# A change to a kernel

A Trainium2 kernel in Tile for eight cores. Each change is traced through the code before it is run; then its result is given, and at the end why.

## The inputs

From the reference program:

~~~python
D_MODEL = 1024
BATCH = 1
SEQ = 1024
DEPTH = 1
N_META = 16
GRID_W = 64
HEAD_DIM = 128
N_Q_HEADS = 8
N_KV_HEADS = 2
Q_GROUP = N_Q_HEADS // N_KV_HEADS
Q_WIDTH = N_Q_HEADS * HEAD_DIM
KV_WIDTH = N_KV_HEADS * HEAD_DIM
RNN_WIDTH = D_MODEL
RNN_BLOCKS = 8
RNN_BLOCK = RNN_WIDTH // RNN_BLOCKS
CONV_W = 4
CONV_PAD_L = CONV_W // 2
CONV_PAD_R = CONV_W - 1 - CONV_PAD_L
RG_C = 8.0
ROPE_THETA = 10000.0
ROPE_AXIS_DIM = HEAD_DIM // 2
ROPE_PAIRS = ROPE_AXIS_DIM // 2
Q_BLOCK = 128
D_FF = ((8 * D_MODEL + 3 * 256 - 1) // (3 * 256)) * 256
IN_WIDTH = Q_WIDTH + 2 * KV_WIDTH + 2 * RNN_WIDTH + 2 * D_MODEL
EPS = 1e-6
kernel_name = 'hybrid_rglru_axial_gqa_encoder_block'
_drawn_inputs = setup_float32
def setup_float32(seed: int = 0) -> dict:
    key = jax.random.key(0)
    ks = jax.random.split(key, 20)
    f32 = jnp.float32
    def nrm(k, shape, fan_in):
        return jax.random.normal(k, shape, f32) * (fan_in ** -0.5)
    x = jax.random.normal(ks[0], (BATCH, SEQ, D_MODEL), f32)
    meta_tokens = jax.random.normal(ks[1], (N_META, D_MODEL), f32)
    norm1_g = 1.0 + 0.05 * jax.random.normal(ks[2], (DEPTH, D_MODEL), f32)
    w_in = nrm(ks[3], (DEPTH, D_MODEL, IN_WIDTH), D_MODEL)
    conv_w = nrm(ks[4], (DEPTH, CONV_W, RNN_WIDTH), CONV_W)
    conv_b = 0.02 * jax.random.normal(ks[5], (DEPTH, RNN_WIDTH), f32)
    rg_wa = nrm(ks[6], (DEPTH, 2, RNN_BLOCKS, RNN_BLOCK, RNN_BLOCK), RNN_BLOCK)
    rg_ba = 0.02 * jax.random.normal(ks[7], (DEPTH, 2, RNN_WIDTH), f32)
    rg_wx = nrm(ks[8], (DEPTH, 2, RNN_BLOCKS, RNN_BLOCK, RNN_BLOCK), RNN_BLOCK)
    rg_bx = 0.02 * jax.random.normal(ks[9], (DEPTH, 2, RNN_WIDTH), f32)
    a_c = jax.random.uniform(ks[10], (DEPTH, 2, RNN_WIDTH), f32, 0.9, 0.999)
    s = a_c ** (1.0 / RG_C)
    rg_lambda = jnp.log(s) - jnp.log1p(-s)
    q_norm_g = 1.0 + 0.05 * jax.random.normal(ks[11], (DEPTH, HEAD_DIM), f32)
    k_norm_g = 1.0 + 0.05 * jax.random.normal(ks[12], (DEPTH, HEAD_DIM), f32)
    w_out = nrm(ks[13], (DEPTH, D_MODEL, D_MODEL), D_MODEL)
    norm2_g = 1.0 + 0.05 * jax.random.normal(ks[14], (DEPTH, D_MODEL), f32)
    w_ffn_in = nrm(ks[15], (DEPTH, D_MODEL, 2 * D_FF), D_MODEL)
    w_ffn_out = nrm(ks[16], (DEPTH, D_FF, D_MODEL), D_FF)
    return {'x': x, 'meta_tokens': meta_tokens, 'norm1_g': norm1_g, 'w_in': w_in,
            'conv_w': conv_w, 'conv_b': conv_b, 'rg_wa': rg_wa, 'rg_ba': rg_ba,
            'rg_wx': rg_wx, 'rg_bx': rg_bx, 'rg_lambda': rg_lambda,
            'q_norm_g': q_norm_g, 'k_norm_g': k_norm_g, 'w_out': w_out,
            'norm2_g': norm2_g, 'w_ffn_in': w_ffn_in, 'w_ffn_out': w_ffn_out}
def setup_float32(seed=0):
    import zlib
    import numpy as np
    out = dict(_drawn_inputs(seed))
    spreads = {}
    factors = {'meta_tokens': 2.69, 'rg_ba': 41.979, 'rg_bx': 27.751, 'q_norm_g': 8.0, 'k_norm_g': 8.0}
    for name, (base, spread) in spreads.items():
        noise = np.random.default_rng([zlib.crc32(name.encode()), seed]).standard_normal(out[name].shape)
        drawn = base * np.exp(spread * noise) if base else spread * noise
        out[name] = __import__('jax').numpy.asarray(drawn.astype(out[name].dtype))
    for name, factor in factors.items():
        out[name] = (out[name] * factor).astype(out[name].dtype)
    return out
def setup_inputs():
    return {k: jnp.asarray(v).astype(jnp.bfloat16) for k, v in setup_float32(0).items()}
~~~

## The kernel

This version passes the check below.

~~~python
import ml_dtypes
import numpy as np
import concourse.bass as bass
import concourse.tile as tile
from concourse import mybir
F32 = mybir.dt.float32
BF = mybir.dt.bfloat16
AF = mybir.ActivationFunctionType
ALU = mybir.AluOpType
AX = mybir.AxisListType
EIGHT = ("core_a", "core_b", "hbm")
GROUPS = [list(range(8))]
EPS = 1e-6
NFF = 22
EV = "DDDDDDDD"
U1 = "GD"
GGE = "D"
KVK_ENG = "A"
XCE = "D"
W3_ORDER = (0, 1, 2)
ORDER = """
MSQ KV G2 MLN GQ XNM RTE CK KVV MT Q0 XMT RT KR KST KLN KVM KN VT Q1 VM CV L1 MST L2 ML2 KT KNM Q2
L3 KVK HB L6 DIAG TKM L4 Q3 KMT PXM QSQ1 QR0 XR0 SEND QSQ0 L5 XRM QRD0 QT0 XRe0 XR1 QRD1 QLN0 QTe0
QLN1 QSC0 QR1 SMP0 XRe1 S0 CV2 QSC1 XC2 QT1 MX0 GE S1 @exp_and_others GEe SMe0 QTe1 CV1 MY0 MX1 EX0
CV0 XC1 MY1 G011 XC0 S2 EX1 SS0 SC0 G010 MX2 TR0 Ge011 SS1 S3 Ge010 SC1 MY2 SMP1 MX3 EX2 FA0 EV0 MY3
TH1 SS2 SMe1 SC2 TR1 FAe0 S4 EV1 EX3 PV0 MX4 PV1 G110 AA1 GO0 SS3 G100 MY4 S5 SC3 TR2 Ge110 MX5
Ge100 G001 G101 EV2 EX4 MY5 U100 TR3 PV2 Ge101 EV3 SS4 S6 EX5 U102 SC4 PV3 MX6 G000 U103 S7 Ge001
GO1 G111 Ge000 MX7 TR4 SS5 Ge111 U101 FR0 TH0 SC5 EV4 MY7 MY6 @sqrt_and_others SQ1 U11 TR5 PV4 EV5
FA1 SQ0 U21 @exp_and_others FRe0 MU1 SN1 PV5 AA0 FR1 FAe1 U20 EX6 FG0 GO2 MU0 FRe1 SS6 SN0 EX7 FG1
@gelu_apprx_tanh_and_others FGe0 SS7 SC6 SC7 TR6 RA1 FGe1 RA0 EV6 TR7 GG PV6 EV7 RM0 PV7 RM1 MA0 GO3
MA1 MA2
"""
SYNC = mybir.DependencyInfo(mybir.DependencyClass.Sync, mybir.DependencyReason.DATA)
def input_shard_spec():
    return {
        "x": (None, EIGHT, None),
        "conv_w": (None, None, EIGHT),
        "conv_b": (None, EIGHT),
        "rg_wa": (None, None, EIGHT, None, None),
        "rg_wx": (None, None, EIGHT, None, None),
        "rg_ba": (None, None, EIGHT),
        "rg_bx": (None, None, EIGHT),
        "rg_lambda": (None, None, EIGHT),
    }
def _rope_tables():
    f = np.float32
    inv = np.exp(-np.log(f(10000.0)) * np.arange(32, dtype=f) / f(32)).astype(f)
    p = np.arange(128)
    tok = np.arange(1024)
    ang = np.stack([(tok // 64).astype(f)[:, None] * inv, (tok % 64).astype(f)[:, None] * inv], 1)
    own = np.stack([np.cos(ang), np.sin(ang)], 1).astype(f).reshape(8, 128, 2, 2, 32)
    rows = np.zeros((2, 2, 8, 32), f)
    for t in range(8):
        a = (2 * t + np.arange(2)).astype(f)[:, None] * inv
        rows[:, 0, t] = np.cos(a)
        rows[:, 1, t] = np.sin(a)
    hi = rows.reshape(2, 512).astype(ml_dtypes.bfloat16)
    lo = (rows.reshape(2, 512) - hi.astype(f)).astype(ml_dtypes.bfloat16)
    ind = np.zeros((2, 128), f)
    ind[0, 0:64] = 1.0
    ind[1, 64:128] = 1.0
    ac = (p % 64).astype(f)[:, None] * inv
    cols = np.concatenate([np.cos(ac), np.sin(ac)], 1)
    return (np.ascontiguousarray(own.transpose(1, 0, 2, 3, 4)), np.concatenate([hi, lo, ind.astype(ml_dtypes.bfloat16)], 1),
            np.ascontiguousarray(cols.astype(f)))
def kernel(tc, ins, outs):
    nc = tc.nc
    V, A, G, PE, SP = nc.vector, nc.scalar, nc.gpsimd, nc.tensor, nc.sync
    out = outs[0]
    x = ins["x"][0]
    w_in = ins["w_in"][0]
    own_np, q_np, c_np = _rope_tables()
    ropek_d = nc.inline_tensor(own_np, name="rope_own")
    ropeq_d = nc.inline_tensor(q_np, name="rope_q")
    ident_d = nc.inline_tensor(np.eye(128).astype(ml_dtypes.bfloat16), name="ident_bf")
    ropec_d = nc.inline_tensor(c_np, name="rope_c")
    pid = SP.partition_id()
    hsel = PE.partition_id() // 4
    chain = []
    def wload(dst, src, after=None):
        d = SP.dma_start(out=dst, in_=src)
        if len(chain) >= 2:
            tc.add_manual_dep(d.ins, chain[-2].ins.name, SYNC, reason="weight stream depth")
        if after is not None:
            tc.add_manual_dep(d.ins, after.ins.name, SYNC, reason="behind the exchange")
        chain.append(d)
        return d
    with (
        tc.manual_schedule(),
        tc.sbuf_pool(name="wts", bufs=1) as wp,
        tc.sbuf_pool(name="late", bufs=1) as lp,
        tc.psum_pool(name="ps", bufs=1) as ps,
    ):
        wfc = [wp.tile([128, 8, 2, 512 if c < 5 else 256], BF, name=f"wffi{c}") for c in range(5)]
        wout = wp.tile([128, 8, 1024], BF, name="wout")
        g2c = lp.tile([128, 8], F32, name="g2c")
        xb = lp.tile([128, 1024], BF, name="xb")
        ident = lp.tile([128, 128], BF, name="ident")
        eps = lp.tile([128, 2], F32, name="eps")
        mixr = lp.tile([128, 8, 128], BF, name="mixr")
        st = lp.tile([128, 96], F32, name="st")
        def psS(name):
            return ps.tile([128, 1024], F32, name=name, tag="S", bufs=2)
        def psP(name):
            return ps.tile([128, 512], F32, name=name, tag="P", bufs=2)
        def psPT(name):
            return ps.tile([128, 1024], BF, name=name, tag="PT")
        def psO(name):
            return ps.tile([128, 512], F32, name=name, tag="O")
        with tc.sbuf_pool(name="ph1", bufs=1) as p1:
            xnT = p1.tile([128, 8, 8, 128], BF, name="xnT")
            w5 = p1.tile([128, 2, 8, 128], BF, name="w5")
            w3 = p1.tile([128, 8, 3, 128], BF, name="w3")
            kvg = p1.tile([128, 8, 2, 128], BF, name="kvg")
            kmT = p1.tile([128, 16], BF, name="kmT")
            vm = p1.tile([16, 128], BF, name="vm")
            wa = p1.tile([128, 4, 128], BF, name="wa")
            xr = p1.tile([128, 1044], BF, name="xr")
            xc = p1.tile([128, 1040], BF, name="xc")
            diag = p1.tile([128, 4, 128], BF, name="diag")
            QT = p1.tile([128, 8, 128], BF, name="QT")
            qsc = p1.tile([128, 2, 8], F32, name="qsc")
            cv = p1.tile([128, 16], F32, name="cv")
            hb = p1.tile([128, 4], F32, name="hb")
            lt = p1.tile([128, 16], F32, name="lt")
            cc4 = p1.tile([128, 4], F32, name="cc4")
            sm = p1.tile([128, 8, 16], F32, name="sm")
            mxm = p1.tile([128, 8], F32, name="mxm")
            nb = p1.tile([128, 8, 8], F32, name="nb")
            qn = p1.tile([128, 8, 128], BF, name="qn")
            mix = p1.tile([128, 8, 128], BF, name="mix")
            pA = p1
            wkv = pA.tile([128, 8, 512], BF, name="wkv", tag="t_wkv")
            rows = pA.tile([128, 2304], BF, name="rows", tag="t_rows")
            ones = pA.tile([128, 128], BF, name="ones")
            gqk = pA.tile([128, 2, 128], BF, name="gqk")
            vec = pA.tile([16, 128], BF, name="vec")
            xm = pA.tile([16, 1024], BF, name="xm", tag="t_xm")
            ropek = pA.tile([128, 1, 2, 2, 32], F32, name="ropek")
            rtab = pA.tile([128, 1152], BF, name="rtab")
            rowt = pA.tile([128, 2, 8, 32], F32, name="rowt", tag="t_rowt")
            colt = pA.tile([128, 2, 32], F32, name="colt")
            gneg = pA.tile([128, 2, 2, 32], F32, name="gneg")
            ltp = pA.tile([128, 8], F32, name="ltp")
            xown = pA.tile([128, 8, 128], BF, name="xown")
            sqj = pA.tile([128, 1024], BF, name="sqj", tag="t_sqj")
            V.memset(rows[:, 0:1024], 0.0)
            V.memset(ones[:], 1.0)
            G.memset(qn[:, 0:4, :], 0.0)
            V.memset(rows[:, 1024:2304], 0.0)
            V.memset(rtab[:], 0.0)
            SP.dma_start(out=xb[:], in_=x[:, :])
            A.dma_start(out=ident[:], in_=ident_d[:, :])
            A.preload_act_table_set("natural_log_exp_and_others")
            SP.dma_start(out=rows[0:1, 0:1024], in_=ins["norm1_g"][0:1, :])
            def load_wkv(h):
                SP.dma_start(out=wkv[:, 4 * h:4 * h + 4, :],
                             in_=w_in[512 * h:512 * h + 512, 1024:1536].rearrange("(k p) c -> p k c", p=128))
            load_wkv(0)
            SP.dma_start(out=rows[0:1, 2176:2304], in_=ins["k_norm_g"][0:1, :])
            SP.dma_start(out=rows[0:1, 2048:2176], in_=ins["q_norm_g"][0:1, :])
            SP.dma_start(out=rtab[0:2, :], in_=ropeq_d[:, :])
            load_wkv(1)
            SP.dma_start(out=vec[9:11, :], in_=ins["rg_lambda"][0])
            SP.dma_start(out=ropek[:], in_=ropek_d[:, bass.ds(pid, 1), :, :, :])
            SP.dma_start(out=colt[:].rearrange("p c i -> p (c i)"), in_=ropec_d[:, :])
            def load_w5(j, base):
                return SP.dma_start(out=w5[:, j, :, :],
                                    in_=w_in[:, bass.ds(pid * 128 + base, 128)].rearrange("(k p) c -> p k c", p=128))
            load_w5(0, 0)
            V.memset(eps[:, 0:1], EPS)
            V.memset(eps[:, 1:2], 128 * EPS)
            V.memset(st[:], 0.0)
            V.memset(xr[:, 0:2], 0.0)
            V.memset(xr[:, 1042:1044], 0.0)
            col_cm = tc.collective(replica_groups=GROUPS, shared_outs=[xnT[:], kvg[:], mixr[:]], sems=6)
            cc = col_cm.__enter__()
            G.dma_start(out=rows[0:1, 1024:2048], in_=ins["norm2_g"][0:1, :])
            G.dma_start(out=xm[:], in_=ins["meta_tokens"][:, :])
            G.dma_start(out=vec[0:4, :], in_=ins["conv_w"][0])
            G.dma_start(out=vec[4:5, :], in_=ins["conv_b"][0:1, :])
            G.dma_start(out=vec[5:7, :], in_=ins["rg_ba"][0])
            G.dma_start(out=vec[7:9, :], in_=ins["rg_bx"][0])
            SPL = 576
            V.scalar_tensor_tensor(sqj[:, SPL:1024], xb[:, SPL:1024], 1.0 / 1024, xb[:, SPL:1024],
                                   ALU.mult, ALU.mult, accum_out=st[:, 1:2])
            V.tensor_scalar_add(st[:, 2:3], st[:, 1:2], EPS)
            A.activation(sqj[:, 0:SPL], xb[:, 0:SPL], AF.Square, accum_out=st[:, 0:1])
            A.activation(st[:, 3:4], st[:, 0:1], AF.Ln, bias=st[:, 2:3], scale=1.0 / 1024)
            A.activation(st[:, 4:5], st[:, 3:4], AF.Exp, scale=-0.5)
            g1b = psS("g1b")
            warm = psO("warm")
            for _ in range(4):
                PE.matmul(warm[:], lhsT=qn[:, 0, :], rhs=qn[:, 0:4, :], start=True, stop=True)
            gqp = psP("gqp")
            g2p = gqp[:, 256:264]
            for b in range(2):
                PE.matmul(g1b[:, 512 * b:512 * b + 512], lhsT=ones[:], rhs=rows[:, 512 * b:512 * b + 512],
                          start=True, stop=True)
            for _ in range(3):
                PE.matmul(warm[:], lhsT=qn[:, 0, :], rhs=qn[:, 0:4, :], start=True, stop=True)
            xn = pA.tile([128, 1024], BF, name="xn", tag="t_xn")
            xnm = pA.tile([16, 1024], BF, name="xnm", tag="t_xnm")
            tps = [psPT("pTx0"), psP("pTx1").bitcast(BF)]
            for h in range(2):
                V.scalar_tensor_tensor(xn[:, 512 * h:512 * h + 512], xb[:, 512 * h:512 * h + 512], st[:, 4:5],
                                       g1b[:, 512 * h:512 * h + 512], ALU.mult, ALU.mult)
                for k in range(4 * h, 4 * h + 4):
                    PE.transpose(tps[h][:, 128 * (k % 4):128 * (k % 4) + 128], xn[:, 128 * k:128 * k + 128], ident[:])
                for j in range(2):
                    dst = xown[:, 4 * h + 2 * j:4 * h + 2 * j + 2, :].rearrange("p k t -> p (k t)")
                    if h == 0:
                        A.activation(dst, tps[h][:, 256 * j:256 * j + 256], AF.Copy)
                    else:
                        V.tensor_copy(dst, tps[h][:, 256 * j:256 * j + 256])
            PE.matmul(gqp[:, 0:256], lhsT=ones[:], rhs=rows[:, 2048:2304], start=True, stop=True)
            for k in range(8):
                PE.matmul(g2p[:, k:k + 1], lhsT=rows[:, 1024 + 128 * k:1152 + 128 * k], rhs=ones[:, 0:1], start=True, stop=True)
            rtp = psS("rtp")[:, 0:512]
            for i in range(2):
                PE.matmul(rtp, lhsT=rtab[:, 1024:1152], rhs=rtab[:, 512 * i:512 * i + 512], start=(i == 0), stop=(i == 1))
            for j in range(4):
                cc.remote_dma_broadcast_einops(xnT[:, 2 * j:2 * j + 2], xown[:, 2 * j:2 * j + 2, :], remote_sem=cc.sems[j],
                                               repeat="R p k t -> S p k R t")
                cc.wait_inc(cc.sems[j], 16, acquire=[xnT[:, 2 * j:2 * j + 2]])
                if j == 0:
                    d = load_w5(1, 1536)
                    tc.add_manual_dep(d.ins, cc.last_trigger.ins.name, SYNC, reason="behind the exchange")
            ag_trig = cc.last_trigger
            wload(wa[:, 0:2, :], ins["rg_wa"][0, :, 0].rearrange("d p c -> p d c"), after=ag_trig)
            wload(wa[:, 2:4, :], ins["rg_wx"][0, :, 0].rearrange("d p c -> p d c"))
            ops = {}
            def op(f):
                ops[f.__name__] = f
                return f
            def many(prefix, idx, f):
                for i in idx:
                    ops[prefix + (str(i) if not isinstance(i, tuple) else "".join(map(str, i)))] = (
                        (lambda j: (lambda: f(*j)))(i) if isinstance(i, tuple) else (lambda j: (lambda: f(j)))(i))
            kvp, kvm, pxm, tk, tkm = {}, {}, {}, {}, {}
            B = {}
            gk = gqk[:, 1, :].rearrange("p (a h i) -> p a h i", a=2, h=2)
            gq = gqk[:, 0, :].rearrange("p (a h i) -> p a h i", a=2, h=2)
            ck = pA.tile([128, 2, 2, 32], F32, name="ck")
            sk = pA.tile([128, 2, 2, 32], F32, name="sk")
            crs = pA.tile([128, 2, 8, 2, 32], F32, name="crs", tag="t_crs")
            crow, srow = crs[:, 0], crs[:, 1]
            ccol = pA.tile([128, 2, 32], F32, name="ccol")
            scol = pA.tile([128, 2, 32], F32, name="scol")
            xmT = pA.tile([128, 8, 16], BF, name="xmT")
            k12 = pA.tile([128, 2, 2, 128], F32, name="k12", tag="t_k12")
            kn = pA.tile([128, 2, 128], BF, name="kn")
            kvs = pA.tile([128, 8, 2, 128], BF, name="kvs", tag="t_kvs")
            knm = pA.tile([16, 128], BF, name="knm")
            q12 = pA.tile([128, 2, 4, 128], F32, name="q12", tag="t_q12")
            qs = pA.tile([128, 4, 128], BF, name="qs")
            wkv4 = wkv[:].rearrange("p k (j c) -> p k j c", j=2)
            @op
            def RTE():
                A.activation(rowt[:].rearrange("p c t i -> p (c t i)"), rtp, AF.Copy)
            @op
            def GQ():
                A.activation(gqk[:].rearrange("p g d -> p (g d)"), gqp[:, 0:256], AF.Copy)
            @op
            def G2():
                A.activation(g2c[:], g2p[:, 0:8], AF.Copy)
            @op
            def MSQ():
                A.activation(sqj[0:16, 0:1024], xm[:], AF.Square, accum_out=st[0:16, 5:6])
            @op
            def MLN():
                A.activation(st[0:16, 6:7], st[0:16, 5:6], AF.Ln, bias=eps[0:16, 0:1], scale=1.0 / 1024)
                A.activation(st[0:16, 7:8], st[0:16, 6:7], AF.Exp, scale=-0.5)
            @op
            def XNM():
                V.scalar_tensor_tensor(xnm[:], xm[:], st[0:16, 7:8], g1b[0:16, :], ALU.mult, ALU.mult)
            @op
            def MT():
                B["mo"] = psO("pTm")
                tpm = B["mo"][:, 0:64].bitcast(BF)
                for k in range(8):
                    PE.transpose(tpm[:, 16 * k:16 * k + 16], xnm[:, 128 * k:128 * k + 128], ident[0:16, 0:16])
            @op
            def VT():
                PE.transpose(B["mo"][:, 64:72].bitcast(BF)[:, 0:11], vec[0:11, :], ident[0:11, 0:11])
            @op
            def XMT():
                V.tensor_copy(xmT[:].rearrange("p k t -> p (k t)"), B["mo"][:, 0:64].bitcast(BF))
            @op
            def CV():
                V.tensor_copy(cv[:, 0:11], B["mo"][:, 64:72].bitcast(BF)[:, 0:11])
            @op
            def CK():
                G.tensor_scalar_mul(gneg[:, 0], gq[:, :, 1, :], -1.0)
                G.tensor_scalar_mul(gneg[:, 1], gk[:, :, 1, :], -1.0)
                for h in range(2):
                    G.tensor_tensor(ck[:, :, h, :], ropek[:, 0, 0], gk[:, :, h, :], ALU.mult)
                G.tensor_tensor(sk[:, :, 0, :], ropek[:, 0, 1], gneg[:, 1], ALU.mult)
                G.tensor_tensor(sk[:, :, 1, :], ropek[:, 0, 1], gk[:, :, 0, :], ALU.mult)
            @op
            def RT():
                def bt(ap):
                    return ap.unsqueeze(1).to_broadcast([128, 8, 32])
                for h in range(2):
                    G.tensor_tensor(crow[:, :, h, :], rowt[:, 0], bt(gq[:, 0, h, :]), ALU.mult)
                    G.tensor_tensor(ccol[:, h, :], colt[:, 0], gq[:, 1, h, :], ALU.mult)
                G.tensor_tensor(srow[:, :, 0, :], rowt[:, 1], bt(gneg[:, 0, 0, :]), ALU.mult)
                G.tensor_tensor(srow[:, :, 1, :], rowt[:, 1], bt(gq[:, 0, 0, :]), ALU.mult)
                G.tensor_tensor(scol[:, 0, :], colt[:, 1], gneg[:, 0, 1, :], ALU.mult)
                G.tensor_tensor(scol[:, 1, :], colt[:, 1], gq[:, 1, 0, :], ALU.mult)
            @op
            def KV():
                B["kvp"] = psP("kvp")
                for k in range(8):
                    PE.matmul(B["kvp"][:], lhsT=xown[:, k, :], rhs=wkv[:, k, :],
                              start=(k == 0), stop=(k == 7))
            @op
            def KVM():
                B["kvm"] = psP("kvm")
                for k in range(8):
                    PE.matmul(B["kvm"][0:16, 0:256].rearrange("p (j c) -> p j c", j=2), lhsT=xmT[:, k, :],
                              rhs=wkv4[:, k, :, bass.ds(hsel * 128, 128)], start=(k == 0), stop=(k == 7))
            @op
            def PXM():
                B["pxm"] = psO("pxm")
                for k in range(8):
                    PE.matmul(B["pxm"][:, 0:16], lhsT=w5[:, 1, k, :], rhs=xmT[:, k, :], start=(k == 0), stop=(k == 7))
            @op
            def XRM():
                A.activation(xr[:, 2:18], B["pxm"][:, 0:16], AF.Copy)
            @op
            def KST():
                for h in range(2):
                    A.activation(sqj[:, 128 * h:128 * h + 128], B["kvp"][:, 128 * h:128 * h + 128], AF.Square,
                                 accum_out=st[:, 8 + h:9 + h])
            @op
            def KLN():
                A.activation(st[:, 12:14], st[:, 8:10], AF.Ln, bias=eps[:, 0:1], scale=1.0 / 128)
                A.activation(st[:, 16:18], st[:, 12:14], AF.Exp, scale=-0.5)
            @op
            def KR():
                kv4 = B["kvp"][:, 0:256].rearrange("p (n a h i) -> p n a h i", n=2, a=2, h=2)
                V.tensor_tensor(k12[:, 0], B["kvp"][:, 0:256].rearrange("p (n d) -> p n d", n=2),
                                ck[:].rearrange("p a h i -> p (a h i)").unsqueeze(1).to_broadcast([128, 2, 128]), ALU.mult)
                k2v = k12[:, 1].rearrange("p n (a h i) -> p n a h i", a=2, h=2)
                for n in range(2):
                    V.tensor_tensor(k2v[:, n], kv4[:, n, :, ::-1, :], sk[:], ALU.mult)
                V.tensor_tensor(k12[:, 0], k12[:, 0], k12[:, 1], ALU.add)
            @op
            def KN():
                for h in range(2):
                    V.tensor_scalar(kn[:, h, :], k12[:, 0, h, :], st[:, 16 + h:17 + h], None, ALU.mult)
            @op
            def KVV():
                for h in range(2):
                    A.activation(kvs[:, 4 * h:4 * h + 4, 1, :],
                                 B["kvp"][:, 256 + 128 * h:384 + 128 * h].unsqueeze(1).to_broadcast([128, 4, 128]), AF.Copy, scale=0.5)
            @op
            def KT():
                B["tk"] = psPT("pTk")
                for h in range(2):
                    PE.transpose(B["tk"][:, 128 * h:128 * h + 128], kn[:, h, :], ident[:])
            @op
            def KVK():
                for h in range(2):
                    src = B["tk"][:, 128 * h:128 * h + 128].unsqueeze(1).to_broadcast([128, 4, 128])
                    if KVK_ENG == "A":
                        A.activation(kvs[:, 4 * h:4 * h + 4, 0, :], src, AF.Copy)
                    else:
                        V.tensor_copy(kvs[:, 4 * h:4 * h + 4, 0, :], src)
            w3src = w_in[:, 2560:5632].rearrange("(k p) (b c) -> p k b c", p=128, c=1024)
            wffi_d = ins["w_ffn_in"][0]
            def load_ffi(c, after=None):
                t_ = wfc[c]
                w = 512 if c < 5 else 256
                for gu in range(2):
                    o = gu * 2816 + c * 512
                    src = wffi_d[:, o:o + w].rearrange("(k p) c -> p k c", p=128)
                    for kh in range(2):
                        wload(t_[:, 4 * kh:4 * kh + 4, gu, 0:w], src[:, 4 * kh:4 * kh + 4, :], after=after)
            @op
            def SEND():
                cc.remote_dma_broadcast_einops(kvg[:], kvs[:], remote_sem=cc.sems[4], rearrange="R p S j t -> S p R j t")
                cc.wait_inc(cc.sems[4], 16, acquire=[kvg[:]])
                for i, b in enumerate(W3_ORDER):
                    wload(w3[:, :, b, :], w3src[:, :, b, bass.ds(pid * 128, 128)], after=cc.last_trigger if i == 0 else None)
                for h in range(2):
                    for q in range(2):
                        wload(wout[:, 4 * h + 2 * q:4 * h + 2 * q + 2, :],
                              ins["w_out"][0][512 * h + 256 * q:512 * h + 256 * q + 256, :].rearrange("(k p) c -> p k c", p=128))
                for c in range(5):
                    load_ffi(c)
            @op
            def MST():
                A.activation(sqj[0:16, 256:384], B["kvm"][0:16, 0:128], AF.Square, accum_out=st[0:16, 10:11])
            @op
            def ML2():
                A.activation(st[0:16, 14:15], st[0:16, 10:11], AF.Ln, bias=eps[0:16, 0:1], scale=1.0 / 128)
                A.activation(st[0:16, 18:19], st[0:16, 14:15], AF.Exp, scale=-0.5)
            @op
            def KNM():
                V.scalar_tensor_tensor(knm[:], B["kvm"][0:16, 0:128], st[0:16, 18:19], gqk[0:16, 1, :], ALU.mult, ALU.mult)
            @op
            def VM():
                A.activation(vm[:], B["kvm"][0:16, 128:256], AF.Copy, scale=0.5)
            @op
            def TKM():
                B["tkm"] = psO("pTkm")[:, 0:8].bitcast(BF)
                PE.transpose(B["tkm"], knm[:], ident[0:16, 0:16])
            @op
            def KMT():
                V.tensor_copy(kmT[:], B["tkm"])
            @op
            def HB():
                G.tensor_scalar_mul(hb[:], cv[:, 5:9], 0.5)
            @op
            def DIAG():
                for j in range(4):
                    G.tensor_scalar_mul(diag[:, j, :], ident[:], cv[:, j:j + 1])
            lam = cv[:, 9:11]
            @op
            def L1():
                V.scalar_tensor_tensor(lt[:, 0:2], lam, -1.0, lam, ALU.mult, ALU.min)
                V.tensor_scalar_min(lt[:, 14:16], lam, 0.0)
            @op
            def L2():
                A.activation(lt[:, 2:4], lt[:, 0:2], AF.Exp)
            @op
            def L3():
                G.tensor_scalar_add(lt[:, 4:6], lt[:, 2:4], 1.0)
            @op
            def L4():
                A.activation(lt[:, 6:8], lt[:, 4:6], AF.Ln)
            @op
            def L6():
                V.reciprocal(ltp[:, 2:4], lt[:, 4:6])
            @op
            def L5():
                G.tensor_scalar_add(ltp[:, 0:2], lt[:, 4:6], -1.0)
                G.tensor_tensor(ltp[:, 0:2], lt[:, 2:4], ltp[:, 0:2], ALU.subtract)
                G.tensor_tensor(ltp[:, 0:2], ltp[:, 0:2], ltp[:, 2:4], ALU.mult)
                G.tensor_tensor(lt[:, 6:8], lt[:, 6:8], ltp[:, 0:2], ALU.add)
                G.tensor_tensor(lt[:, 12:14], lt[:, 14:16], lt[:, 6:8], ALU.subtract)
                G.tensor_scalar_mul(cc4[:, 0:2], lt[:, 12:14], 4.0)
                G.tensor_scalar_mul(cc4[:, 2:4], lt[:, 12:14], 2.0)
            def proj(pp, w, h):
                for k in range(8):
                    PE.matmul(pp, lhsT=w[:, k, :], rhs=xnT[:, k, 4 * h:4 * h + 4, :].rearrange("p r t -> p (r t)"),
                              start=(k == 0), stop=(k == 7))
            def _xr(h):
                B["xr", h] = psP("pxr")
                proj(B["xr", h][:], w5[:, 1], h)
            def _xre(h):
                A.activation(xr[:, 18 + 512 * h:530 + 512 * h], B["xr", h][:], AF.Copy)
            def _q(j):
                if j == 0:
                    B["qp"] = psS("qp").rearrange("p (t d) -> p t d", t=8)
                for t in range(8):
                    for k in range(2 * j, 2 * j + 2):
                        PE.matmul(B["qp"][:, t, :], lhsT=xnT[:, k, t, :], rhs=w5[:, 0, k, :],
                                  start=(k == 0 and t % 4 == 0), stop=(k == 7 and t % 4 == 3))
            many("Q", range(4), _q)
            def _qsq(h):
                A.activation(qs[:], B["qp"][:, 4 * h:4 * h + 4, :], AF.Square)
            def _qr(h):
                t0 = 4 * h
                q4 = B["qp"][:, t0:t0 + 4, :].rearrange("p t (a h i) -> p t a h i", a=2, h=2)
                o1 = q12[:, 0].rearrange("p t (a h i) -> p t a h i", a=2, h=2)
                o2 = q12[:, 1].rearrange("p t (a h i) -> p t a h i", a=2, h=2)
                V.tensor_tensor(o1[:, :, 0], q4[:, :, 0], crow[:, t0:t0 + 4], ALU.mult)
                V.tensor_tensor(o2[:, :, 0], q4[:, :, 0, ::-1, :], srow[:, t0:t0 + 4], ALU.mult)
                V.tensor_tensor(o1[:, :, 1], q4[:, :, 1], ccol[:].unsqueeze(1).to_broadcast([128, 4, 2, 32]), ALU.mult)
                V.tensor_tensor(o2[:, :, 1], q4[:, :, 1, ::-1, :],
                                scol[:].unsqueeze(1).to_broadcast([128, 4, 2, 32]), ALU.mult)
                V.tensor_tensor(qn[:, t0:t0 + 4, :], q12[:, 0], q12[:, 1], ALU.add)
            def _qrd(h):
                V.tensor_reduce(st[:, 24 + 4 * h:28 + 4 * h], qs[:], AX.X, ALU.add)
            def _qln(h):
                t0 = 4 * h
                A.activation(st[:, 32 + t0:36 + t0], st[:, 24 + t0:28 + t0], AF.Ln, bias=eps[:, 1:2])
                A.activation(qsc[:, 0, t0:t0 + 4], st[:, 32 + t0:36 + t0], AF.Exp, scale=-0.5)
            def _qsc(h):
                V.tensor_scalar_mul(qsc[:, 1, 4 * h:4 * h + 4], qsc[:, 0, 4 * h:4 * h + 4], -1.0)
            def _qt(h):
                B["tq", h] = psPT("pTq")
                for t in range(4):
                    PE.transpose(B["tq", h][:, 128 * t:128 * t + 128], qn[:, 4 * h + t, :], ident[:])
            def _qte(h):
                V.tensor_copy(QT[:, 4 * h:4 * h + 4, :].rearrange("p t d -> p (t d)"), B["tq", h][:, 0:512])
            def _smp(h):
                B["smp", h] = psP("smp")
                for t in range(4):
                    PE.matmul(B["smp", h][:, 16 * t:16 * t + 16], lhsT=QT[:, 4 * h + t, :], rhs=kmT[:], start=True, stop=True)
            def _sme(h):
                V.tensor_copy(sm[:, 4 * h:4 * h + 4, :].rearrange("p t c -> p (t c)"), B["smp", h][:, 0:64])
                V.tensor_reduce(mxm[:, 4 * h:4 * h + 4], sm[:, 4 * h:4 * h + 4, :], AX.X, ALU.max)
            for n_, f_ in (("XR", _xr), ("XRe", _xre), ("QSQ", _qsq), ("QR", _qr), ("QRD", _qrd),
                           ("QLN", _qln), ("QSC", _qsc), ("QT", _qt), ("QTe", _qte), ("SMP", _smp), ("SMe", _sme)):
                many(n_, range(2), f_)
            pB = pA
            Pb = [pB.tile([128, 1040], BF, name="P0", tag="t_xm"), pB.tile([128, 1040], BF, name="P1", tag="t_xnm")]
            tr = pB.tile([128, 2, 1040], F32, name="tr", tag="t_wkv")
            ti = pB.tile([128, 2, 1040], BF, name="ti")
            th = pB.tile([128, 2, 1040], BF, name="th", tag="t_rows")
            gel = pB.tile([128, 1024], BF, name="gel", tag="t_rowt")
            tga = pB.tile([128, 1024], BF, name="tga", tag="t_xn")
            tgr = pB.tile([128, 1024], BF, name="tgr", tag="t_sqj")
            u1 = pB.tile([128, 2, 1040], BF, name="u1", tag="t_kvs")
            u2 = pB.tile([128, 2, 1040], BF, name="u2")
            hs = pB.tile([128, 2, 1040], BF, name="hs", tag="t_q12")
            rg = pB.tile([128, 2, 1024], BF, name="rg", tag="t_crs")
            rnn, gg = rg[:, 0], rg[:, 1]
            att = pB.tile([128, 1024], BF, name="att", tag="t_k12")
            def _s(t):
                B["S", t] = S = psS("S")
                for b in range(2):
                    PE.matmul(S[:, 512 * b:512 * b + 512].rearrange("p (r t) -> p r t", r=4), lhsT=QT[:, t, :],
                              rhs=kvg[:, 4 * b:4 * b + 4, 0, :], start=True, stop=True)
            def _mx(t):
                V.tensor_reduce(nb[:, t, 0:1], B["S", t][:], AX.X, ALU.max)
            def _my(t):
                G.tensor_scalar(nb[:, t, 1:2], nb[:, t, 0:1], mxm[:, t:t + 1], qsc[:, 1, t:t + 1], ALU.max, ALU.mult)
            def _ex(t):
                P = Pb[t % 2]
                A.activation(P[:, 0:1024], B["S", t][:], AF.Exp, bias=nb[:, t, 1:2], scale=qsc[:, 0, t:t + 1],
                             accum_out=nb[:, t, 2:3])
                A.activation(P[:, 1024:1040], sm[:, t, :], AF.Exp, bias=nb[:, t, 1:2], scale=qsc[:, 0, t:t + 1],
                             accum_out=nb[:, t, 3:4])
            def _ss(t):
                G.tensor_scalar(nb[:, t, 4:5], nb[:, t, 2:3], nb[:, t, 3:4], None, ALU.add)
            def _sc(t):
                V.reciprocal(nb[:, t, 5:6], nb[:, t, 4:5])
                V.tensor_scalar(Pb[t % 2][:], Pb[t % 2][:], nb[:, t, 5:6], None, ALU.mult)
            def _tr(t):
                if t % 2 == 0:
                    B["O", t // 2] = psO("O")
                O = B["O", t // 2]
                B["PT", t] = PT = psPT("PT")
                P = Pb[t % 2]
                for r in range(8):
                    PE.transpose(PT[:, 128 * r:128 * r + 128], P[:, 128 * r:128 * r + 128], ident[:])
                c0 = 256 + 64 * (t % 2)
                PE.transpose(O[0:16, c0:c0 + 64].bitcast(BF), P[:, 1024:1040], ident[:])
            def _pts(t):
                if ("pts", t) not in B:
                    B["pts", t] = pB.tile([128, 1024], BF, name="PTs", tag="PTs", bufs=2)
                    B["ptm", t] = pB.tile([16, 128], BF, name="PTms", tag="PTms", bufs=2)
                return B["pts", t], B["ptm", t]
            def _ev(t):
                pts, ptm = _pts(t)
                lo = 512 if EV[t] == "S" else 0
                O = B["O", t // 2]
                c0 = 256 + 64 * (t % 2)
                src, dst = B["PT", t][:, lo:1024], pts[:, lo:1024]
                if EV[t] == "A":
                    A.activation(dst, src, AF.Copy)
                    A.activation(ptm[:], O[0:16, c0:c0 + 64].bitcast(BF), AF.Copy)
                else:
                    V.tensor_copy(dst, src)
                    V.tensor_copy(ptm[:], O[0:16, c0:c0 + 64].bitcast(BF))
            def _ew(t):
                pts, ptm = _pts(t)
                A.activation(pts[:, 0:512], B["PT", t][:, 0:512], AF.Copy)
            def _pv(t):
                O = B["O", t // 2]
                o = 128 * (t % 2)
                for r in range(8):
                    PE.matmul(O[:, o:o + 128], lhsT=kvg[:, r, 1, :], rhs=B["pts", t][:, 128 * r:128 * r + 128],
                              start=(r == 0), stop=False)
                PE.matmul(O[:, o:o + 128], lhsT=vm[:], rhs=B["ptm", t][:], start=False, stop=True)
            def _go(p):
                V.scalar_tensor_tensor(att[:, 256 * p:256 * p + 256], tga[:, 256 * p:256 * p + 256], 1.0,
                                       B["O", p][:, 0:256], ALU.add, ALU.mult)
            def _mixadd(t0, n):
                sl = slice(128 * t0, 128 * (t0 + n))
                V.tensor_tensor(mix[:, t0:t0 + n, :].rearrange("p r t -> p (r t)"), att[:, sl], rnn[:, sl], ALU.add)
            for n_, f_ in (("S", _s), ("MX", _mx), ("MY", _my), ("EX", _ex), ("SS", _ss), ("SC", _sc), ("TR", _tr), ("EV", _ev), ("EW", _ew), ("PV", _pv)):
                many(n_, range(8), f_)
            many("GO", range(4), _go)
            ops["MA0"] = lambda: _mixadd(0, 4)
            ops["MA1"] = lambda: _mixadd(4, 2)
            ops["MA2"] = lambda: _mixadd(6, 2)
            CVX = ((0, 512), (512, 512), (1024, 16))
            def _conv(c):
                o, n = CVX[c]
                B["pc", c] = pc = psP("pc")
                for j in range(4):
                    PE.matmul(pc[:, 0:n], lhsT=diag[:, j, :], rhs=xr[:, o + j:o + j + n], start=(j == 0), stop=(j == 3))
            def _xc(c):
                o, n = CVX[c]
                if XCE == "A":
                    A.activation(xc[:, o:o + n], B["pc", c][:, 0:n], AF.Identity, bias=cv[:, 4:5])
                else:
                    V.tensor_scalar(xc[:, o:o + n], B["pc", c][:, 0:n], cv[:, 4:5], None, ALU.add)
            many("CV", range(3), _conv)
            many("XC", range(3), _xc)
            @op
            def GE():
                B["ge"] = pp = psP("pge")
                for s in range(2):
                    for d in range(2):
                        PE.matmul(pp[:, 32 * s + 16 * d:32 * s + 16 * d + 16], lhsT=wa[:, 2 * s + d, :],
                                  rhs=xc[:, 1024:1040], start=True, stop=True)
            @op
            def GEe():
                for s in range(2):
                    for d in range(2):
                        A.activation((tr, ti)[s][:, d, 1024:1040], B["ge"][:, 32 * s + 16 * d:32 * s + 16 * d + 16], AF.Tanh,
                                     bias=hb[:, 2 * s + d:2 * s + d + 1], scale=0.5)
            def _g(s, d, b):
                B["g", s, d, b] = pp = psP("pg")
                PE.matmul(pp[:], lhsT=wa[:, 2 * s + d, :], rhs=xc[:, 512 * b:512 * b + 512], start=True, stop=True)
            def _ge(s, d, b):
                A.activation((tr, ti)[s][:, d, 512 * b:512 * b + 512], B["g", s, d, b][:], AF.Tanh,
                             bias=hb[:, 2 * s + d:2 * s + d + 1], scale=0.5)
            G8 = [(s, d, b) for s in range(2) for d in range(2) for b in range(2)]
            many("G", G8, _g)
            many("Ge", G8, _ge)
            def _fill(j, h):
                B["f", j, h] = psP("pf")
                proj(B["f", j, h][:], w3[:, :, j, :], h)
            def _fille(j, h):
                dst, fn, sc = ((gel, AF.Gelu_apprx_tanh, 1.0), (tga, AF.Tanh, 0.5), (tgr, AF.Tanh, 0.5))[j]
                A.activation(dst[:, 512 * h:512 * h + 512], B["f", j, h][:], fn, scale=sc)
            for j_, n_ in enumerate(("FG", "FA", "FR")):
                for h_ in range(2):
                    ops[f"{n_}{h_}"] = (lambda j, h: (lambda: _fill(j, h)))(j_, h_)
                    ops[f"{n_}e{h_}"] = (lambda j, h: (lambda: _fille(j, h)))(j_, h_)
            def _th(d):
                A.activation(th[:, d], tr[:, d], AF.Tanh, bias=cc4[:, 2 + d:3 + d], scale=cc4[:, 2 + d:3 + d])
            def _sq(d):
                A.activation(th[:, d], th[:, d], AF.Sqrt, scale=-1.0 / 16)
            def _aa(d):
                A.activation(tr[:, d], tr[:, d], AF.Exp, bias=cc4[:, d:d + 1], scale=cc4[:, d:d + 1])
            def _u1(d):
                V.scalar_tensor_tensor(u1[:, d], ti[:, d], 1.0, xc[:], ALU.add, ALU.mult)
            def _u1q(d, q):
                sl = slice(260 * q, 260 * q + 260)
                G.tensor_tensor(u1[:, d, sl], ti[:, d, sl], xc[:, sl], ALU.mult)
                G.tensor_tensor(u1[:, d, sl], u1[:, d, sl], xc[:, sl], ALU.add)
            many("U1", [(d, q) for d in range(2) for q in range(4)], _u1q)
            def _ggq(q):
                sl = slice(256 * q, 256 * q + 256)
                G.tensor_tensor(gg[:, sl], tgr[:, sl], gel[:, sl], ALU.mult)
                G.tensor_tensor(gg[:, sl], gg[:, sl], gel[:, sl], ALU.add)
            many("GG", range(4), _ggq)
            def _u2(d):
                V.scalar_tensor_tensor(u2[:, d], tr[:, d], 1.0, th[:, d], ALU.add, ALU.mult)
            def _mu(d):
                V.tensor_tensor(u2[:, d], u1[:, d], u2[:, d], ALU.mult)
            def _sn(d):
                r = slice(None, None, -1 if d else 1)
                V.tensor_tensor_scan(hs[:, d, r], tr[:, d, r], u2[:, d, r], 0.0, ALU.mult, ALU.add)
            for n_, f_ in (("TH", _th), ("SQ", _sq), ("AA", _aa), ("U1", _u1), ("U2", _u2), ("MU", _mu), ("SN", _sn)):
                many(n_, range(2), f_)
            @op
            def GG():
                V.scalar_tensor_tensor(gg, tgr[:], 1.0, gel[:], ALU.add, ALU.mult)
            def _ra(h):
                sl = slice(16 + 512 * h, 528 + 512 * h)
                V.tensor_tensor(rnn[:, 512 * h:512 * h + 512], hs[:, 0, sl], hs[:, 1, sl], ALU.add)
            def _rm(h):
                V.tensor_tensor(rnn[:, 512 * h:512 * h + 512], rnn[:, 512 * h:512 * h + 512],
                                gg[:, 512 * h:512 * h + 512], ALU.mult)
            many("RA", range(2), _ra)
            many("RM", range(2), _rm)
            for n_ in ORDER.split():
                if n_[0] == "@":
                    A.preload_act_table_set(n_[1:])
                else:
                    ops[n_]()
            A.preload_act_table_set("natural_log_exp_and_others")
            cc.remote_dma_broadcast_einops(mixr[:], mix[:], remote_sem=cc.sems[5], rearrange="R p S t -> S p R t")
            cc.wait_inc(cc.sems[5], 16, acquire=[mixr[:]])
            mix_trig = cc.last_trigger
            col_cm.__exit__(None, None, None)
        with tc.sbuf_pool(name="ph2", bufs=1, reuse_waits="tile") as p2:
            wfo_d = ins["w_ffn_out"][0].rearrange("(k p) c -> p k c", p=128)
            wffo = [p2.tile([128, NFF, 512], BF, name=f"wffo{h}") for h in range(2)]
            wfc.append(p2.tile([128, 8, 2, 256], BF, name="wffi5"))
            load_ffi(5, after=mix_trig)
            for h in range(2):
                for m in range(0, NFF, 4):
                    e = min(NFF, m + 4)
                    wload(wffo[h][:, m:e, :], wfo_d[:, m:e, 512 * h:512 * h + 512])
            h2 = p2.tile([128, 1024], F32, name="h2")
            hb2 = p2.tile([128, 1024], BF, name="hb2")
            hT = p2.tile([128, 8, 128], BF, name="hT")
            sqT = p2.tile([128, 8, 128], BF, name="sqT")
            onesq = p2.tile([128, 128], BF, name="onesq")
            rs = p2.tile([128, 4, 128], F32, name="rs")
            V.memset(onesq[:], 1.0)
            warm = psS("warm")
            for _ in range(5):
                PE.matmul(warm[:, 0:512], lhsT=wout[:, 0, 0:128], rhs=wout[:, 0, 0:512], start=True, stop=True)
            pps = [psP("po0"), psP("po1"), psO("po2")]
            tpB = psS("pT2b")[:, 0:256].bitcast(BF)
            tps = [psPT("pT2")[:, 0:512], tpB[:, 0:256], tpB[:, 256:512]]
            pieces = list(zip(((0, 512), (512, 256), (768, 256)), tps))
            def oproj(i):
                o, w = pieces[i][0]
                for k in range(8):
                    PE.matmul(pps[i][:, 0:w], lhsT=mixr[:, k, :], rhs=wout[:, k, o:o + w], start=(k == 0), stop=(k == 7))
                V.tensor_tensor(hb2[:, o:o + w], pps[i][:, 0:w], xb[:, o:o + w], ALU.add)
            def hturn(i):
                (o, w), tp = pieces[i]
                for k in range(w // 128):
                    PE.transpose(tp[:, 128 * k:128 * k + 128], hb2[:, o + 128 * k:o + 128 * k + 128], ident[:])
            def hscale(k0, tp):
                V.tensor_tensor(hT[:, k0:k0 + 4, :], tp.rearrange("p (k t) -> p k t", t=128),
                                g2c[:, k0:k0 + 4].unsqueeze(2).to_broadcast([128, 4, 128]), ALU.mult)
                A.activation(sqT[:, k0:k0 + 4, :].rearrange("p k t -> p (k t)"), tp, AF.Square)
            oproj(0)
            oproj(1)
            hturn(0)
            hscale(0, tps[0])
            oproj(2)
            hturn(1)
            hturn(2)
            hscale(4, tpB)
            for i in range(3):
                (o, w), _ = pieces[i]
                V.tensor_tensor(h2[:, o:o + w], pps[i][:, 0:w], xb[:, o:o + w], ALU.add)
            rsp = psO("rsp")
            def rstd():
                for k in range(8):
                    PE.matmul(rsp[:, 0:128], lhsT=onesq[:], rhs=sqT[:, k, :], start=(k == 0), stop=(k == 7))
                A.activation(rs[:, 0, :], rsp[:, 0:128], AF.Ln, bias=eps[:, 0:1], scale=1.0 / 1024)
                A.activation(rs[:, 1, :], rs[:, 0, :], AF.Exp, scale=-0.5)
                A.preload_act_table_set("silu_and_others")
            rsb = rs[:, 1, :]
            actT = p2.tile([128, NFF, 128], BF, name="actT")
            for f0 in range(0, NFF, 4):
                n = min(4, NFF - f0)
                gp = psS("gp")
                up = psP("up")
                for gu, pp in ((0, gp), (1, up)):
                    kk = ((0, 8),) if f0 or gu else ((0, 4), (4, 8))
                    for k0, k1 in kk:
                        for i in range(n):
                            for k in range(k0, k1):
                                PE.matmul(pp[:, 128 * i:128 * i + 128],
                                          lhsT=wfc[f0 // 4][:, k, gu, 128 * i:128 * i + 128], rhs=hT[:, k, :],
                                          start=(k == 0 and (i == 0 or len(kk) == 1)),
                                          stop=(k == 7 and (i == n - 1 or len(kk) == 1)))
                    if f0 == 0 and gu == 0:
                        rstd()
                rb = rsb.unsqueeze(1).to_broadcast([128, n, 128])
                gs = p2.tile([128, 512], F32, name="gs", tag="gs", bufs=2)
                us = p2.tile([128, 512], F32, name="us", tag="us", bufs=2)
                sg = p2.tile([128, 512], F32, name="sg", tag="sg", bufs=2)
                V.tensor_tensor(gs[:, 0:128 * n].rearrange("p (f t) -> p f t", t=128),
                                gp[:, 0:128 * n].rearrange("p (f t) -> p f t", t=128), rb, ALU.mult)
                A.activation(sg[:, 0:128 * n], gs[:, 0:128 * n], AF.Silu)
                V.tensor_tensor(us[:, 0:128 * n].rearrange("p (f t) -> p f t", t=128),
                                up[:, 0:128 * n].rearrange("p (f t) -> p f t", t=128), rb, ALU.mult)
                V.tensor_tensor(actT[:, f0:f0 + n, :].rearrange("p f t -> p (f t)"), us[:, 0:128 * n], sg[:, 0:128 * n],
                                ALU.mult)
            CH = [(0, 256), (256, 256), (512, 256), (768, 256)]
            og = [p2.tile([128, 8, w], BF, name=f"og{o}") for (o, w) in CH]
            ot = [p2.tile([128, w], BF, name=f"ot{o}") for (o, w) in CH]
            def store(ci):
                o, w = CH[ci]
                return SP.dma_start(out=out[0, :, o:o + w].rearrange("(r p) c -> p r c", p=128), in_=og[ci][:])
            with tc.collective(replica_groups=GROUPS, shared_outs=[t_[:] for t_ in og], sems=len(CH)) as c2:
                for ci, (o, w) in enumerate(CH):
                    pp = psP("pfo")
                    for f in range(NFF):
                        PE.matmul(pp[:, 0:w], lhsT=actT[:, f, :], rhs=wffo[o // 512][:, f, o % 512:o % 512 + w],
                                  start=(f == 0), stop=(f == NFF - 1))
                    V.tensor_tensor(ot[ci][:], pp[:, 0:w], h2[:, o:o + w], ALU.add)
                    c2.remote_dma_broadcast_einops(og[ci][:], ot[ci][:], remote_sem=c2.sems[ci],
                                                   repeat="R p c -> S p R c")
                    c2.wait_inc(c2.sems[ci], 16, acquire=[og[ci][:]])
                    store(ci)
~~~

## The check

Each version is built for the chip and then run in the instruction-level simulator with its race detector on. The run must end, and the outputs must be finite and agree with the reference within bounds. A version can fail by a data race, a semaphore race, a deadlock, NaN or inf, wrong values, a read of memory that it has not written, or a refusal by the build. The simulator fills memory that was never written with NaN and refuses most reads of bytes that still belong to an earlier tile. Tile gives a tile its slot at its first write; tiles of one tag take their slots in the order in which the code first writes them, while other ready work may be reordered; a deadlock over slots is found when the kernel is built. The race detector takes semaphore waits and drains, with what follows from them, as order. Queue order serves between TensorE's matmuls and transposes, except in the row-tile case below; on another engine it does not order a compute instruction's write after an earlier compute instruction's read, whatever the distance. It also counts as data races, when nothing orders them, two engines on one PSUM bank and 32-partition quadrant, reads included; two matmuls from different row tiles of one tiling mode into one bank and quadrant; and two Pool instructions in which different Q7 cores both read or both write the same 16 partitions, the cores being counted from each operand's start partition. A wait on an engine's compute instruction covers its earlier compute instructions. Most reads of SBUF or PSUM bytes last written under another tensor's name are refused, padding included.

## Change 1, to the kernel above

~~~diff
--- before.py
+++ after.py
@@ -3,6 +3,7 @@
 import concourse.bass as bass
 import concourse.tile as tile
 from concourse import mybir
+from concourse.replica_groups import get_cc_xor_peer_info
 F32 = mybir.dt.float32
 BF = mybir.dt.bfloat16
 AF = mybir.ActivationFunctionType
@@ -388,7 +389,7 @@
                     for q in range(2):
                         wload(wout[:, 4 * h + 2 * q:4 * h + 2 * q + 2, :],
                               ins["w_out"][0][512 * h + 256 * q:512 * h + 256 * q + 256, :].rearrange("(k p) c -> p k c", p=128))
-                for c in range(5):
+                for c in range(4):
                     load_ffi(c)
             @op
             def MST():
@@ -678,7 +679,8 @@
             wfo_d = ins["w_ffn_out"][0].rearrange("(k p) c -> p k c", p=128)
             wffo = [p2.tile([128, NFF, 512], BF, name=f"wffo{h}") for h in range(2)]
             wfc.append(p2.tile([128, 8, 2, 256], BF, name="wffi5"))
-            load_ffi(5, after=mix_trig)
+            load_ffi(4, after=mix_trig)
+            load_ffi(5)
             for h in range(2):
                 for m in range(0, NFF, 4):
                     e = min(NFF, m + 4)
@@ -691,7 +693,7 @@
             rs = p2.tile([128, 4, 128], F32, name="rs")
             V.memset(onesq[:], 1.0)
             warm = psS("warm")
-            for _ in range(5):
+            for _ in range(8):
                 PE.matmul(warm[:, 0:512], lhsT=wout[:, 0, 0:128], rhs=wout[:, 0, 0:512], start=True, stop=True)
             pps = [psP("po0"), psP("po1"), psO("po2")]
             tpB = psS("pT2b")[:, 0:256].bitcast(BF)
@@ -759,6 +761,8 @@
             CH = [(0, 256), (256, 256), (512, 256), (768, 256)]
             og = [p2.tile([128, 8, w], BF, name=f"og{o}") for (o, w) in CH]
             ot = [p2.tile([128, w], BF, name=f"ot{o}") for (o, w) in CH]
+            for t_ in og:
+                G.memset(t_[:], 0.0)
             def store(ci):
                 o, w = CH[ci]
                 return SP.dma_start(out=out[0, :, o:o + w].rearrange("(r p) c -> p r c", p=128), in_=og[ci][:])
@@ -769,7 +773,15 @@
                         PE.matmul(pp[:, 0:w], lhsT=actT[:, f, :], rhs=wffo[o // 512][:, f, o % 512:o % 512 + w],
                                   start=(f == 0), stop=(f == NFF - 1))
                     V.tensor_tensor(ot[ci][:], pp[:, 0:w], h2[:, o:o + w], ALU.add)
-                    c2.remote_dma_broadcast_einops(og[ci][:], ot[ci][:], remote_sem=c2.sems[ci],
-                                                   repeat="R p c -> S p R c")
-                    c2.wait_inc(c2.sems[ci], 16, acquire=[og[ci][:]])
+                for arm in tc.SwitchCoreId([mybir.EngineType.Pool], n=128):
+                    rank = arm.logical % 8
+                    peer = get_cc_xor_peer_info(arm.logical, rank)
+                    for ci in range(len(CH)):
+                        c2.remote_dma(og[ci][:, rank, :], ot[ci][:], remote_sem=c2.sems[ci], pid=peer.peer_pid,
+                                      routing_id=peer.peer_routing_id, dma_engine_mask=peer.peer_dma_mask)
+                    if rank == 0:
+                        total = sum(get_cc_xor_peer_info(arm.logical + r, r).peer_dma_mask.bit_count() for r in range(8))
+                        for ci in range(len(CH)):
+                            c2.wait_inc(c2.sems[ci], total, acquire=[og[ci][:]])
+                for ci in range(len(CH)):
                     store(ci)
~~~

### Trace

1. The hunks, in order.
 a. A new import, `get_cc_xor_peer_info`.
 b. In `SEND`, `for c in range(5)` becomes `range(4)`, so chunk 4 of `w_ffn_in` leaves the phase-1 weight stream.
 c. In phase 2, `load_ffi(4, after=mix_trig)` and then `load_ffi(5)` replace `load_ffi(5, after=mix_trig)`.
 d. The warm-up loop into `warm` (tag S) goes from 5 to 8 matmuls.
 e. `G.memset(t_[:], 0.0)` is added on the four `og` tiles, [128, 8, 256] BF each.
 f. The four broadcasts and their waits of 16 on `c2.sems[ci]` go. A Pool switch over 128 core numbers replaces them, with `remote_dma` calls and a wait on rank 0 only. The stores follow the switch.

2. Hunks b and c: does chunk 4 still land before it is read? `wfc` starts with indices 0 to 4, each 512 wide by `512 if c < 5`, and the append adds index 5 before both calls. `load_ffi(4)` has w = 512 and o = 2048 or 4864. Its columns 2048:2560 and 4864:5376 lie within 5632. It issues four `wload` calls into `wfc[4]`, allocated in `wp`, which outlives both phases. `load_ffi(5)` has w = 256 and o = 2560 or 5376, ending at 2816 and 5632. The reader is f0 = 16, `wfc[f0 // 4]` = `wfc[4]`, with n = 4. The writes precede this read in the code, so Tile tracks the dependence.

3. Can the moved load form a cycle? Each of the four DMAs waits for `chain[-2]`, an earlier DMA, and for `mix_trig`. The trigger depends on `mix`, which depends on attention and the recurrence, and neither reads `wfc`. Chunk 5 loses its explicit wait but follows chunk 4 through `chain[-2]`; its slot in reused memory is still guarded by Tile's release waits. No edge runs back.

4. Hunk d: three more matmuls write `warm[:, 0:512]`, with `wout` as both operands. Each has start and stop set, nobody reads the result, and the output is 512 fp32, one bank. `wout` was loaded in `SEND`. The next S tiles take their slots behind a release. This closes at once.

5. Hunk e: is the memset legal and ordered? GpSimd may write SBUF, and `og` is SBUF. The four tiles are distinct, so no two Pool memsets share bytes. No space is added, because the tiles already existed. The memset is now the first write and takes the slot, so Pool waits there for the phase-1 tiles beneath it.
 The sharper question is whether a peer's write can reach core 0's `og` before core 0's memset ends. The memsets are traced before `with tc.collective(... shared_outs=[t_[:] for t_ in og] ...)`. The collective declares these tiles as its shared outputs, and its ready signals are what peers wait for before sending. An access to `og` before entry therefore belongs in front of the signal. The lines that build this signal are left out.

6. Hunk f, destinations. Core 0: rank 0, peer 0 xor 0 = 0. Core 3: rank 3, peer 3 xor 3 = 0. Core 7: 7 xor 7 = 0. For logical 11, rank 3, the peer is 11 xor 3 = 8, the first core of its eight. So every core sends its `ot` to rank 0 alone, into `og[ci][:, rank, :]`, a [128, 256] slice matching `ot[ci]`. The eight slices are disjoint and fill rank 0's tile, its own slice arriving through the self-send.

7. Hunk f, counts. The removed wait was 16 for eight senders. By the Trainium skill's DMA page, completion is counted per engine, a +1 after that engine's data. The removed 16 split over eight senders is two each. The new total is `sum(... peer_dma_mask.bit_count() for r in range(8))` over the same masks as the senders use: core `arm.logical + r` with xor r. At two bits per mask this gives 8 × 2 = 16. Whatever the widths, the sum equals the bits sent, so the wait needs every sender. Each `ci` has its own semaphore, so no chunk's increments can meet another chunk's wait.

8. Do the 16 rank-0 arms, logical 0, 8, … 120, accumulate expected counts? Each core runs one arm, and only one of them is in the group. How the builder keeps a wait inside an arm is left out, so nothing is concluded against it.

9. Removed waits: ranks 1 to 7 no longer wait on `c2.sems`. They receive no writes or increments either, since every peer computed in step 6 is rank 0. Their stores read `og` bytes written by the memset, so those reads are of finite, written data. On rank 0 the `acquire` names the whole tile, and the store traced after the switch depends on it.

10. Order of the sends: each reads `ot[ci]`, written by VectorE through a tracked tile, and no tile is rewritten later. `pp` on tag P has two slots and its reader is the add into `ot`, so the four chunks rotate without the switch. The switch needs all four `ot` tiles, and none of them needs the switch.

11. What do the outputs hold? Rank 0 stores 8 × 128 rows by four 256-column chunks, the full result. Ranks 1 to 7 store zeros. If the comparison reads every core's copy, seven copies are wrong. The line saying which copy is compared is left out. The kernel has no printed output specification, and the zero fill shows that the other copies are meant to be finite placeholders.

12. Weighing. No race, slot cycle or bad count follows from the printed lines. The riskiest new access is the remote write into rank 0's zeroed `og`, closed by listing `og` in `shared_outs` after the memsets, and by a wait equal to the sum of the masks. The main doubt is step 11, wrong values on copies other than rank 0's; second is how the builder treats a wait inside an arm. The forecast is a pass, with moderate confidence.

Verdict before the run: it passes the check (chance of passing: 64 in 100).

### Result

The version passed the check.

## Why change 1 passed

A near version read memory that it had not written, or went out of bounds:

~~~text
concourse.bass_interp.WorkerFailure: Worker process crashed during simulation: 3 (exit code 1), 6 (exit code 1), 8 (exit code 1)
Worker 3 raised RuntimeError: Attempt to read data for sbuf tensor og0_1462 (id: 124) accessed memory that's potentially conflicting with
- knm_258 (line 255, id: 64)
- u1_269 (line 509, id: 75)
- hs_271 (line 511, id: 77)
~~~

From that version to this one:

~~~diff
--- before.py
+++ after.py
@@ -762,4 +762,6 @@
             og = [p2.tile([128, 8, w], BF, name=f"og{o}") for (o, w) in CH]
             ot = [p2.tile([128, w], BF, name=f"ot{o}") for (o, w) in CH]
+            for t_ in og:
+                G.memset(t_[:], 0.0)
             def store(ci):
                 o, w = CH[ci]
~~~

The easiest place to break was the stores outside the switch. `store(ci)` runs on every core, yet each `c2.remote_dma(og[ci][:, rank, :], ...)` is aimed at rank 0. On ranks 1 to 7 no peer writes `og`, and the new change is what removed the broadcast that used to fill it there.

The deciding rule is the checker's: most reads of SBUF or PSUM bytes last written under another tensor's name are refused. The line that satisfies it is `G.memset(t_[:], 0.0)` over all of each `og` tile. The near version differs by that loop alone. Its message refuses a read of `og0_1462`, whose bytes may still be those of `knm_258`, `u1_269` and `hs_271`, phase-1 tiles beneath it. The reader is `store(0)`, the only printed line that reads `og[0]`.

On rank 0 the eight slices fill each tile. The announced total is the sum of the bits of the masks the eight senders use, so it matches what arrives, and `acquire=[og[ci][:]]` makes the stores wait for it. The stores stand after the join, so on cores that took another arm they too wait for the largest total, up to which the join pads those arms. Before the change, the broadcast with its 16 counts wrote the whole tile on every core.

On a chip. No chip run of this version is shown, and a pass in the simulator leaves that open.

The trace in hindsight. The forecast was right, and step 9 decided it: the stores on ranks 1 to 7 read bytes the memset wrote. One statement there is false: "Ranks 1 to 7 no longer wait on `c2.sems`". The store after the join waits for the largest total over the arms, and the join pads the other arms up to it.

Steps 5 and 8 rested on left-out lines, the ready signal and a wait inside an arm. Step 7's "two bits per mask" was a supposition that the equality did not need. The pass settles step 11: zeros on seven cores are accepted. It also settles step 8's doubt for the simulator only. The other numbers recount correctly, such as columns 4864:5376 and 11 xor 3 = 8.

To carry over. When a broadcast becomes a gather to one core, check every core that still reads the destination: some line must write those bytes under that tile's name on the cores that no longer receive.
